# A change to a kernel

A Trainium2 kernel in raw Bass. Each change is traced through the code before it is run; then its result is given, and at the end why.

## The inputs

From the reference program:

~~~python
D_MODEL = 1024
BATCH = 1
SEQ = 256
DEPTH = 2
D_MIX = D_MODEL
HEAD_DIM = 64
A_HEADS = 6
A_DIM = A_HEADS * HEAD_DIM
IDX_HEADS = 4
IDX_DIM = 64
TOPK_MAX = 256
Q_BLOCK = 128
B_HEADS = 6
B_DK = 64
B_DV = 64
B_DIM = B_HEADS * B_DV
HGRN_CHUNK = 64
C_GROUPS = 4
C_DIM = D_MIX - A_DIM - B_DIM
C_GROUP_DIM = C_DIM // C_GROUPS
C_CHUNK = 128
ROPE_THETA = 10000.0
F_DENSE = 2816
N_EXPERTS = 8
TOP_K = 2
F_EXPERT = 3584
N_DENSE = (DEPTH + 1) // 2
N_MOE = DEPTH // 2
EPS = 1e-6
IN_WIDTHS = (A_DIM, HEAD_DIM, HEAD_DIM, IDX_HEADS * IDX_DIM, IDX_DIM, IDX_HEADS, B_HEADS * B_DK, B_HEADS * B_DK, B_HEADS * B_DV, B_HEADS * B_DV, 2 * C_DIM)
IN_DIM = sum(IN_WIDTHS)
NSA_HEADS = 6
NSA_KV_GROUPS = 2
NSA_REP = NSA_HEADS // NSA_KV_GROUPS
N_BRANCH = 3
CMP_LEN = 32
CMP_STRIDE = 16
CMP_HIDDEN = 2 * HEAD_DIM
SEL_BLOCK = 64
SEL_TOP_N = 16
WINDOW = 512
NSA_Q_BLOCK = 32
MLA_HEADS = 5
MLA_Q_RANK = 256
MLA_KV_RANK = 128
MLA_NOPE_DIM = 64
MLA_ROPE_DIM = 32
MLA_V_DIM = 64
def setup_inputs(seed=0):
    out = dict(first_inputs(seed))
    for name, value in second_inputs(seed + 1).items():
        if name != "x":
            out[name + "_2"] = value
    return out
def setup_inputs(seed=0):
    import zlib
    import numpy as np
    out = dict(_drawn_inputs(seed))
    spreads = {}
    factors = {'hgrn_out_norm': 5.238,
     'gmlp_vnorm_g': 7.005,
     'gmlp_vnorm_b': 5.12,
     'gmlp_b_s': 7.888,
     'ln1_gain_2': 2.981,
     'cmp_pos_k_2': 8.0,
     'cmp_pos_v_2': 11.847,
     'mla_q_norm_2': 8.0,
     'mla_kv_norm_2': 8.0,
     'ret_gn_gain_2': 6.437,
     'ln2_gain_2': 4.414}
    for name, (base, spread) in spreads.items():
        noise = np.random.default_rng([zlib.crc32(name.encode()), seed]).standard_normal(out[name].shape)
        drawn = base * np.exp(spread * noise) if base else spread * noise
        out[name] = __import__('jax').numpy.asarray(drawn.astype(out[name].dtype))
    for name, factor in factors.items():
        out[name] = (out[name] * factor).astype(out[name].dtype)
    return out
~~~

## The kernel

This version passes the check below. Parts that the changes do not touch are left out, as marked.

~~~python
from contextlib import ExitStack
import numpy as np
import concourse.bass as bass
from concourse import mybir
F32 = mybir.dt.float32
I32 = mybir.dt.int32
ALU = mybir.AluOpType
ACT = mybir.ActivationFunctionType
AX = mybir.AxisListType.X
P = 128
S = 256
D = 1024
KD = D // P
DEPTH = 2
HD = 64
# ... lines 16 to 22 left out
NB = S // C
NCMP = 15
CONST = {}
def constants():
    parts = []
    eye = np.eye(P, dtype=np.float32)
    row = np.arange(P)[:, None]
# ... lines 30 to 43 left out
    def turn(heads, at, half):
        m = np.zeros((P, P), np.float32)
        for h in heads:
            for d in range(half):
                a, b = h + at + d, h + at + half + d
# ... lines 49 to 51 left out
    add("turn64", turn((0, 64), 0, 32))
    add("turn16", turn((0, 64), 0, 8))
    add("turn32", turn((0,), 64, 16))
    def rates(theta, dim, heads, at, width=P):
# ... lines 56 to 70 left out
    decay = np.zeros((P, 5, 384), np.float64)
    for h in range(5):
# ... lines 73 to 75 left out
        decay[:, h, :S] = np.where(i >= j, np.exp(np.maximum(i - j, 0) * g), 0.0)
        decay[:, h, S:] = decay[:, h, :P]
    CONST["decay"] = decay.reshape(P, -1).astype(np.float32)
# ... lines 79 to 85 left out
DECAY = CONST.pop("decay")
VEC, VEC_LOADS = {}, []
def vector_rows():
    at = [0, 0, 0]
    for tile, name, rows in ((0, "c", 8), (0, "g_norm_mix", 16), (0, "g_norm_ffn", 16), (0, "g_final", 8),
                             (0, "ln1_gain_2", 16), (0, "ln2_gain_2", 16), (0, "final_gain_2", 8),
                             (0, "mla_q_norm_2", 4), (0, "mla_kv_norm_2", 2), (0, "hgrn_lb_logits", 6),
                             (1, "b_ada", 96), (2, "cmp_pos_k_2", 32), (2, "cmp_pos_v_2", 32)):
# ... lines 94 to 96 left out
    for name, rows in (("onorm", 2), ("ret_gain", 6)):
# ... lines 98 to 119 left out
def stream_items():
    before = [("ada", 0, i) for i in range(4)]
    experts, after = [], []
    for layer in range(DEPTH):
        out = before
        for i in IN1_ORDER:
            if i == 5:
                out += [("ada", 0, 4), ("ada", 0, 5)] * (layer == 0) + [("gmlp", layer)]
            out.append(("in1", layer, i))
        if layer == 0:
            out += [("ada", 0, 6), ("ada", 0, 7), ("ada", 0, 8), ("ada", 0, 9)]
        out += [("out1", layer, h) for h in range(2)]
        if layer == 0:
# ... lines 133 to 138 left out
                out += [("ada", *DENSE_ADA[i]) for i, step in enumerate(DENSE_ADA_AT) if step == n + 2 * D_UNITS]
    before.append(("router",))
    n = len(EXPERT_GROUPS)
    for g in range(n):
        experts += expert_items("egate", g) + expert_items("eup", g)
        if g:
# ... lines 145 to 152 stand in the diff
                after += [(kind, layer, i), (kind + "room", layer, i)]
    assert len(experts) % SLOTS == 0
    return before, experts, after
BEFORE, EXPERTS, AFTER = stream_items()
FIRST_EXPERT = len(BEFORE)
FIRST_AFTER = FIRST_EXPERT + NE * len(EXPERTS)
# ... lines 159 to 164 left out
    def up(self, engine, *name):
        self.last[engine] = self.last.get(engine, 0) + 1
        if name:
            assert (engine, *name) not in self.names, name
            self.names[(engine, *name)] = self.last[engine]
        return 1
    def at(self, engine, *name):
        if self.known is None:
            return 1
        return self.known[(engine, *name)]
    def now(self, engine):
        return self.last[engine]
def program(nc, given, out, known, stop=None, dumps=None):
    count = Counts(known)
    up, at, now = count.up, count.at, count.now
    with ExitStack() as ctx:
# ... lines 181 to 198 left out
        acc = ctx.enter_context(nc.psum_tensor("acc", [P, 4, 512], F32))
# ... lines 200 to 222 left out
        pe_done, act_done = sem("pe_done"), sem("act_done")
        dve_done, pool_done = sem("dve_done"), sem("pool_done")
# ... lines 225 to 251 left out
        def note(n, item):
            kind = item[0]
            if kind == "decay" or (kind == "ada" and item[1:] >= (0, ADA_BY_PE)):
# ... lines 255 to 283 left out
        def loads(item):
# ... lines 285 to 302 left out
            if kind in ("out1", "out2"):
# ... lines 304 to 331 left out
            if kind == "decay":
                return [(s[:, 0:5 * 384], g["decay"])]
            if kind == "router":
                return [(s[:, 0:64].rearrange("p (k e) -> p k e", k=KD), by_rows(g["moe_w_router"][0]))]
            if kind == "cmp":
# ... lines 337 to 340 left out
            if kind == "mla":
# ... lines 342 to 372 left out
        FIRST = slice(CONST["ident"][0], CONST["ones"][0] + P)
        REST = slice(2 * P, CONSTS.shape[1])
# ... lines 375 to 377 left out
        for half in range(2):
            vec_loads.append((vec_rows[r:r + 2, t, half * HD:(half + 1) * HD], g["hgrn_out_norm"]))
# ... lines 380 to 441 left out
        T0, T1 = slice(0, P), slice(P, S)
# ... lines 443 to 510 left out
        def tables_dve(dve):
# ... lines 512 to 520 left out
            for part in TWO_PI_PARTS:
                settle(dve, "dve", dve_done)
                for i in range(4):
                    dve.scalar_tensor_tensor(ang[:, i, :], turns[:, i, :], -float(part), ang[:, i, :], ALU.mult, ALU.add)\
# ... lines 525 to 535 left out
        def ada_vec_pe(pe, i, bank, bank_read):
# ... lines 537 to 545 left out
            for later in range(2):
                for q in range(4):
                    k = 2 * q + later
                    mm = pe.matmul(acc[32 * q:32 * q + 32, bank, :], weights[:, k, :], w[:, k, :], start=not later, stop=bool(later),
                                   skip_group_check=True)
# ... lines 551 to 556 left out
        def ada_sum_pe(pe, i, place, place_read):
# ... lines 558 to 560 left out
            for j in range(4):
                mm = pe.matmul(place[:, j:j + 1], part_sum[i % 2][:, j * P:(j + 1) * P], ones[:, 0:1], start=True, stop=True,
                               skip_group_check=True)
# ... lines 564 to 634 left out
        def keep_busy_pe(pe, n, bank=acc):
# ... lines 636 to 748 left out
        def rope_tile_pe(pe, tag, entry, bank, bank_read, tile_ready):
            name, tile, turn, tab, p0, rows = entry
# ... lines 751 to 755 left out
        def rope_tile_dve(dve, tag, i, entry, bank, tile_ready):
            name, tile, turn, tab, p0, rows = entry
# ... lines 758 to 773 left out
        def outproj_first_pe(pe, item, h, ms, ks):
            w = w_cols(item, 512)
            pe.wait_ge(*landing(item))
            for m in ms:
                for k in ks:
                    pe.matmul(accv[:, 4 * h + m, :], w[:, k, m * P:(m + 1) * P], mixT[:, k, :],
                              start=(k == ks[0] and m % 2 == 0), stop=False, skip_group_check=True)
        def outproj_more_pe(pe, item, h, ms, ks):
            w = w_cols(item, 512)
            for m in ms:
                for k in ks:
                    pe.matmul(accv[:, 4 * h + m, :], w[:, k, m * P:(m + 1) * P], mixT[:, k, :], start=False, stop=False, skip_group_check=True)
        def outproj_last_pe(pe, tag, item, h, ks):
            w = w_cols(item, 512)
            for m in range(4):
                for k in ks:
                    mm = pe.matmul(accv[:, 4 * h + m, :], w[:, k, m * P:(m + 1) * P], mixT[:, k, :],
                                   start=False, stop=(k == ks[-1]), skip_group_check=True)
# ... lines 792 to 805 left out
        Z = lambda o, *shape: carve(SCR, o, *shape)
# ... lines 807 to 813 left out
        def spans(kind):
            return ((0, 15), (16, 31)) if kind == "cmp" else ((0, P), (P, 384))
# ... lines 816 to 830 left out
        def att_turn_pe(pe, tag, u, b):
# ... lines 832 to 834 left out
            if b["kind"] == "cmp":
                for t, (lo, hi) in enumerate(spans("cmp")):
# ... lines 837 to 841 left out
        def att_value_pe(pe, tag, pair, branches):
# ... lines 843 to 849 left out
            for t in range(2):
                for u in pair:
                    b = branches[u]
                    o, probs = head_sum(b), a_probT[tag[0]][u % 2]
                    if b["kind"] == "cmp":
                        if t == 0:
                            mm = pe.matmul(o[:, 0:S], b["v"](0), probs[0:15, 0:S], start=b["opens"], stop=b["last"], skip_group_check=True)
                            mm.then_inc(pe_done, up("pe", "value", tag, u))
                    elif t == 0:
                        pe.matmul(o[:, 0:S], b["v"](0), probs[:, 0:S], start=b["opens"], stop=False, skip_group_check=True)
                    else:
                        mm = pe.matmul(o[:, P:S], b["v"](1), probs[:, S:S + P], start=False, stop=b["last"], skip_group_check=True)
# ... lines 862 to 875 left out
        def att_dve(dve, tag, branches, beside=lambda u: None):
# ... lines 877 to 888 left out
            def probs(u, b):
                dve.wait_ge(act_done, at("act", "exp", tag, u))
                if b["kind"] == "cmp":
                    for t, (lo, hi) in enumerate(spans("cmp")):
# ... lines 893 to 924 left out
        def att_act(act, tag, branches, beside=lambda u: None):
# ... lines 926 to 934 left out
            for u, b in enumerate(branches):
# ... lines 936 to 941 left out
                if b["kind"] == "cmp":
# ... lines 943 to 952 left out
        def plan1(l):
# ... lines 954 to 962 left out
            plan += [(f"iw{t}", items[1], f"t{t}", cols(1, 320, 4 + HD), 4 + HD, 0,
                      [(s_iw[:, t, :], ACT.Copy, 0.5, slice(0, 4)), (s_v[:, t, :], ACT.Copy, 1.0, slice(4, 4 + HD))]) for t in range(2)]
# ... lines 965 to 976 left out
        def index_pe(pe, l, pair):
# ... lines 978 to 982 left out
            for part in range(2):
                for h in (2 * pair, 2 * pair + 1):
                    p0 = HD * (h % 2)
                    q, k = s_iq[p0:p0 + HD, h // 2, :], s_ik[p0:p0 + HD, 0, :]
                    if part == 0:
# ... lines 988 to 1049 left out
        def gmlp_mix_pe(pe, l):
# ... lines 1051 to 1053 left out
            for j in range(2):
                for n in range(2):
                    for p in range(2):
                        i, p0 = 2 * j + p, HD * p
                        o = acc[p0:p0 + HD, j, n * P:(n + 1) * P]
                        pe.matmul(o, c_v[:, n, i * HD:(i + 1) * HD], wsT[:, i, :], start=(n == 0), stop=False, skip_group_check=True)
                for p in range(2):
                    i, p0 = 2 * j + p, HD * p
                    mm = pe.matmul(acc[p0:p0 + HD, j, 0:S].rearrange("p (n t) -> p n t", n=2), ones[0:1, 0:HD],
                                   bs[:, i * P:(i + 1) * P].unsqueeze(1).broadcast_to([1, 2, P]), start=False, stop=True,
                                   skip_group_check=True)
# ... lines 1065 to 1110 left out
        r_state = [flat_h[:, 0:1024].rearrange("p (v b) -> p v b", b=NB), flat_h[:, 1024:2048].rearrange("p (v b) -> p v b", b=NB),
                   Z(3840, HD, NB)]
        r_kT, r_squares = Z(7568, 6, P), Z(1536, 3, S)
        r_pick = [Z(o, 4, HD) for o in (5888, 6144, 6400, 4352, 10640, 10896, 11152, 1536, 1792, 2048, 7184, 4608)]
        r_root = stat[:, 112:124]
        r_whole = stat[:, 64:64 + NP3].rearrange("p (a b) -> p a b", b=NB)
        SCAN = HD // 2
        r_wide = [Z(512 * a, SCAN, NB) for a in range(3)]
# ... lines 1119 to 1121 left out
        def band_psum(j, half):
            n = C - j
            return wrk[:, 2 * (j % 2) + half, 0:24 * n]
# ... lines 1125 to 1131 left out
        def band_pe(pe, l, j):
# ... lines 1133 to 1138 left out
            for half in range(2):
                mm = pe.matmul(band_psum(j, half), headsum, r_qw[j % 2][:, 24 * n * half:24 * n * (half + 1)],
# ... lines 1141 to 1145 left out
            for a in range(3):
                for t in range(2):
                    mm = pe.transpose(accv[:, a, t * P:(t + 1) * P], r_kdec[:, a, t * P:(t + 1) * P], ident)
            mm.then_inc(pe_done, up("pe", "k turned", l))
        def kv_pe(pe, l, a):
            if a == 0:
                pe.wait_ge(act_done, at("act", "kT", l))
# ... lines 1153 to 1185 stand in the diff
                    mm = pe.matmul(accv[rows, 4 + a, b * C:(b + 1) * C], r_state[a][rows, :, b - 1],
                                   r_p[rows, a, b * C:(b + 1) * C], start=True, stop=True, skip_group_check=True)
            mm.then_inc(pe_done, up("pe", "inter", l, a))
        def head_sums_pe(pe, l):
            pe.wait_ge(act_done, at("act", "o squares", l))
            for t in range(2):
                for a in range(3):
                    mm = pe.matmul(wrk[:, 0, 6 * t + 2 * a:6 * t + 2 * a + 2], r_squares[:, a, t * P:(t + 1) * P], headsum[:, 0:P:HD],
                                   start=True, stop=True, skip_group_check=True)
            mm.then_inc(pe_done, up("pe", "o sums", l))
        def head_roots_pe(pe, l):
            pe.wait_ge(dve_done, at("dve", "o roots", l))
            for a in range(3):
                for t in range(2):
                    for h in range(2):
                        n = 6 * t + 2 * a + h
                        mm = pe.matmul(wrk[HD * h:HD * (h + 1), 1 + a // 2, (a % 2) * S + t * P:(a % 2) * S + (t + 1) * P],
                                       r_root[:, n:n + 1].broadcast_to([P, HD]), ident, start=True, stop=True, skip_group_check=True)
# ... lines 1204 to 1207 left out
        def block_keys_act(act, l, j):
            act.wait_ge(dve_done, at("dve", "w", l, j))
            act.activation(grid(r_kdec)[:, :, C - 1 - j:C - j], grid(r_w[j % 2])[:, :, C - 1:C], ACT.Copy)\
               .then_inc(act_done, up("act", "kdec", l) if j == C - 1 else up("act", "kdec part", l, j))
        def turned_keys_act(act, l):
            act.wait_ge(pe_done, at("pe", "k turned", l))
            act.activation(r_kT.rearrange("p (a t) d -> p a (t d)", t=2), accv[:, 0:3, :], ACT.Copy).then_inc(act_done, up("act", "kT", l))
# ... lines 1215 to 1229 left out
        def weigh_dve(dve, l, j):
            f, q, p = grid(b_f), grid(b_q), grid(r_p)
            n, qw = band(j)
            if j:
                settle(dve, "dve", dve_done)
                if j >= 2:
                    dve.wait_ge(act_done, at("act", "kdec part", l, j - 2))
# ... lines 1237 to 1245 left out
        def band_dve(dve, l, j):
# ... lines 1247 to 1254 left out
            for half in range(2):
                dve.tensor_tensor(o[:, 24 * half:24 * half + 24, :], band_psum(j, half).rearrange("p (a c) -> p a c", c=n),
                                  v[:, 24 * half:24 * half + 24, 0:n], ALU.mult)\
                   .then_inc(dve_done, up("dve", "band", l, j) if half else up("dve"))
# ... lines 1259 to 1269 left out
        def picks_pool(pool, l, a):
# ... lines 1271 to 1273 left out
            elif a == 1:
                pool.wait_ge(dve_done, at("dve", "band end", l))
            for n in range(4 * a, 4 * a + 4):
                h, t = n % 4 // 2, n % 2
                pool.tensor_tensor(r_pick[n], K("blocks4").unsqueeze(2).broadcast_to([P, 4, HD]),
# ... lines 1279 to 1291 stand in the diff
                dve.tensor_tensor(r_o[:, a, C:S], r_o[:, a, C:S], accv[:, 4 + a, C:S], ALU.add)\
                   .then_inc(dve_done, up("dve", "o", l) if a == 2 else up("dve"))
        def head_norm_dve(dve, l):
            dve.wait_ge(act_done, at("act", "o squares", l))
            settle(dve, "dve", dve_done)
            dve.scalar_tensor_tensor(r_o, r_o, column("onorm", l), b_g, ALU.mult, ALU.mult).then_inc(dve_done, up("dve"))
# ... lines 1298 to 1358 left out
        def dense_rise_pe(pe, n):
# ... lines 1360 to 1363 left out
            for x in UP_ORDER:
# ... lines 1365 to 1369 left out
                for t in range(d_pairs(d_unit(n))):
                    for k in range(4):
                        if n == 0 and t == 0 and x in (1, 2):
                            pe.wait_ge(act_done, at("act", "h", ("ffn", 0), k if x == 1 else 4 + k))
                        mm = pe.matmul(PRODUCT[x][:, t * P:(t + 1) * P], stationary[x][:, k, t * P:(t + 1) * P], moving[x][:, k, :],
                                       start=(k == 0), stop=(k == 3), skip_group_check=True)
# ... lines 1376 to 1380 left out
        def dense_down_pe(pe, g):
# ... lines 1382 to 1387 left out
            for m in range(KD):
                if g == 0 and m % 2 == 0:
                    pe.wait_ge(d_combined, 7 * (D_RISES - 1) + LAST_READ[(6, 7, 3, 4)[m // 2]])
                for j in range(n // P):
                    mm = pe.matmul(accv[:, m, :], w[:, j, m * P:(m + 1) * P], DENSE_TILES[:, 4 * g + j, :],
                                   start=(g == 0 and j == 0 and m % 2 == 0), stop=(last and j == n // P - 1), skip_group_check=True)
# ... lines 1394 to 1546 left out
        def step1_pe(pe, l, step):
# ... lines 1548 to 1558 left out
            elif kind == "a":
                ada_vec_pe(pe, int(name), bank, bank_read)
            elif kind == "s":
# ... lines 1562 to 1565 left out
        def step1_act(act, l, step):
# ... lines 1567 to 1575 left out
            elif kind == "a":
# ... lines 1577 to 1579 left out
        def step1_dve(dve, l, step):
# ... lines 1581 to 1585 left out
            elif kind == "s":
# ... lines 1587 to 1638 left out
        def block1_act(act, l):
# ... lines 1640 to 1654 left out
                    index_act(act, l, INDEXED_BEHIND[step])
            for j in range(C):
                block_keys_act(act, l, j)
                for step in BESIDE_BANDS[l].get(j, ()):
                    step1_act(act, l, step)
                if j == STATS_AT:
# ... lines 1661 to 1668 stand in the diff
            head_squares_act(act, l)
            norm_act(act, ("ffn", l), residual_of(("mix", l)), gain_col(2 * l + 1), mod_col(l, 24),
                     None, [(dve_done, at("dve", "gain", l, 1))])
        def block1_dve(dve, l):
            tag = ("1", l)
            norm_dve(dve, ("mix", l))
# ... lines 1675 to 1690 left out
            for j in range(C):
# ... lines 1692 to 1701 left out
                    gmlp_norm_dve(dve, l)
                if j == WS_TURNED_AT:
                    gmlp_turned_dve(dve, l)
                if j == WS_MIXED_AT:
                    gmlp_out_dve(dve, l)
                topk_rounds_dve(dve, ROUNDS_BEHIND.get(j, 0))
# ... lines 1708 to 1718 stand in the diff
                gain_dve(dve, 0, 1)
            head_norm_dve(dve, l)
            if l == 0:
                d_weight_sums_dve(dve, 0)
            residual_dve(dve, ("mix", l), mod_col(l, 16), out_waits(tag, out_items("out1", l)))
            norm_dve(dve, ("ffn", l))
# ... lines 1725 to 1770 left out
        def tile_columns(g, j):
            if tiles_of(g) == 4:
                return slice(j * P, (j + 1) * P)
            return slice(2 * P * (j // 2) + j % 2, 2 * P * (j // 2) + 2 * P, 2)
# ... lines 1775 to 1778 left out
        def route_pe(pe):
            pe.wait_ge(*landing(("router",)))
            wr = slot_of(("router",))[:, 0:64].rearrange("p (k e) -> p k e", k=KD)
            for k in range(KD):
                pe.wait_ge(act_done, at("act", "h", ("ffn", 1), k))
                if k:
                    for t in range(2):
                        mm = pe.transpose(flat_acc[:, t * D + (k - 1) * P:t * D + k * P], hT[:, k - 1, t * P:(t + 1) * P], ident)
                    if k == 4:
                        mm.then_inc(pe_done, up("pe", "h half turned"))
                for t in range(2):
                    mm = pe.matmul(wrk[:, 3, t * NE:(t + 1) * NE], hT[:, k, t * P:(t + 1) * P], wr[:, k, :],
                                   start=(k == 0 and t == 0), stop=(k == KD - 1), skip_group_check=True)
# ... lines 1792 to 1802 left out
        def route_act(act):
            by_token = flat_acc.rearrange("p (t d) -> p t d", t=2)
            act.wait_ge(pe_done, at("pe", "h half turned"))
# ... lines 1806 to 1811 left out
        def route_dve(dve):
# ... lines 1813 to 1815 left out
            for t in range(2):
                own = m_logit[:, t, :].unsqueeze(2).broadcast_to([P, NE, NE])
                other = m_logit[:, t, :].unsqueeze(1).broadcast_to([P, NE, NE])
                dve.tensor_tensor(m_cmp[t], other, own, ALU.is_gt).then_inc(dve_done, up("dve"))
                dve.tensor_tensor(m_cmp[2 + t], other, own, ALU.is_equal).then_inc(dve_done, up("dve"))
            settle(dve, "dve", dve_done)
            for t in range(2):
                dve.tensor_tensor(m_cmp[2 + t], m_cmp[2 + t], K("before").rearrange("p (a b) -> p a b", a=NE), ALU.mult)\
# ... lines 1824 to 1868 left out
        def order_dve(dve):
            key = m_count
            own = key.unsqueeze(2).broadcast_to([P, NE, NE])
            other = key.unsqueeze(1).broadcast_to([P, NE, NE])
            dve.tensor_tensor(o_more, other, own, ALU.is_gt).then_inc(ordered, 1)
            dve.tensor_tensor(o_same, other, own, ALU.is_equal).then_inc(ordered, 1)
            dve.wait_ge(ordered, 2)
            dve.tensor_tensor(o_same, o_same, K("before").rearrange("p (a b) -> p a b", a=NE), ALU.mult).then_inc(ordered, 1)
# ... lines 1877 to 1909 left out
        def experts_any_pe(pe):
# ... lines 1911 to 1916 left out
            def rise(e, g, width):
# ... lines 1918 to 1920 left out
                for j in range(tiles_of(g)):
                    i = first_tile(g) + j
                    pe.wait_ge(ffn_act, e * UP_TILES + (base + i - 3))
                    for kind, lo in (("egate", 0), ("eup", S)):
# ... lines 1925 to 1931 left out
                        elif j == tiles_of(g) - 1:
# ... lines 1933 to 1935 left out
            def fall(e, g, blocks):
# ... lines 1937 to 1944 left out
                for item in expert_items("edown", g):
                    arrive(e, item)
                    w = expert_rows(item)
                    for b in range(blocks):
                        for n in range(2):
                            for j in range(4):
                                mm = pe.matmul(acc[:, 2 * b + n, :], E_ACT[g % 2][:, 4 * item[2] + j, b * P:(b + 1) * P],
                                               w[:, j, n * 512:(n + 1) * 512], start=(g == 0 and item[2] == 0 and j == 0),
                                               stop=(g == n_groups - 1 and j == 3), skip_group_check=True)
# ... lines 1954 to 2046 left out
        def rows_at(e, half):
            return slice(half * LIGHT, half * LIGHT + LIGHT)
        def quarter(c):
            return slice(c * THIRTY, c * THIRTY + THIRTY)
# ... lines 2051 to 2070 left out
        def experts_few_pe(pe):
# ... lines 2072 to 2083 left out
            def rise(e, g):
                for kind, lo in (("egate", GATE_AT), ("eup", UP_AT)):
                    banks_read(e, g, kind)
                    for item in expert_items(kind, g):
                        arrive(e, item)
                        w = expert_cols(item)
                        for k, at_ in item_ks(item):
                            for c in range(EXPERT_GROUPS[g][1] // 512):
                                mm = pe.matmul(flat_wrk[:, lo + c * 512:lo + (c + 1) * 512], hT[:, k, 0:P], w[:, at_, c * 512:(c + 1) * 512],
                                               start=(k == 0), stop=(k == KD - 1), skip_group_check=True)
                        mm.then_inc(freed_by_pe, 1)
            def rise_light(e, g):
                n2, n4 = half_width(g), quarter_width(g)
                for kind, lo in (("egate", GATE_AT), ("eup", UP_AT)):
                    banks_read(e, g, kind)
                    for item in expert_items(kind, g):
                        arrive(e, item)
                        w = expert_cols(item)
                        def halves():
                            for k, at_ in item_ks(item):
                                for h in range(2):
                                    mm = pe.matmul(flat_wrk[h * HD:h * HD + HD, lo:lo + n2], hT[:, k, 0:HD], w[:, at_, h * n2:(h + 1) * n2],
                                                   start=(k == 0), stop=(k == KD - 1), skip_group_check=True)
                            return mm
                        def quarters():
                            for k, at_ in item_ks(item):
                                for c in range(4):
                                    mm = pe.matmul(flat_wrk[quarter(c), lo + n2:lo + n2 + n4], hT[:, k, LIGHT:MIDDLE],
                                                   w[:, at_, c * n4:(c + 1) * n4], start=(k == 0 and n2 == 512), stop=(k == KD - 1),
                                                   skip_group_check=True)
# ... lines 2114 to 2123 left out
            def turn_columns(e, g, c):
                if tiles_of(g) == 4:
                    return slice(c * P, (c + 1) * P)
                return slice(2 * P * (c // 2) + c % 2, 2 * P * (c // 2) + 2 * P, 2)
# ... lines 2128 to 2133 left out
            def fall(e, g):
                pe.wait_ge(light_ready, thin_slice(e, g) + 1)
                for item in expert_items("edown", g):
                    arrive(e, item)
                    w = expert_rows(item)
                    for h in range(2):
                        for j in range(4):
                            at_ = (4 * item[2] + j) * P
                            mm = pe.matmul(acc[:, h, :], H_TURNED[:, g % 2, at_:at_ + P], w[:, j, h * 512:(h + 1) * 512],
                                           start=(g == 0 and item[2] == 0 and j == 0), stop=(g == E_LAST and j == 3), skip_group_check=True)
                    mm.then_inc(freed_by_pe, 1)
            def fall_light(e, g):
# ... lines 2146 to 2148 left out
                for item in expert_items("edown", g):
                    arrive(e, item)
                    w = expert_rows(item)
                    def halves():
                        for j in range(4):
                            n = 4 * item[2] + j
                            at_ = (n % per_half) * P + (n // per_half) * HD
                            for h in range(2):
                                mm = pe.matmul(acc[h * HD:h * HD + HD, 0, :], turned[:, at_:at_ + HD], w[:, j, h * 512:(h + 1) * 512],
                                               start=(g == 0 and n == 0), stop=(g == E_LAST and j == 3), skip_group_check=True)
                        return mm
                    def quarters():
                        for j in range(4):
                            n = 4 * item[2] + j
                            at_ = half_width(g) + (n % per_quarter) * P + (n // per_quarter) * THIRTY
                            for c in range(4):
                                mm = pe.matmul(acc[quarter(c), 1, 0:S], turned[:, at_:at_ + THIRTY], w[:, j, c * S:(c + 1) * S],
                                               start=(g == 0 and n == 0), stop=(g == E_LAST and j == 3), skip_group_check=True)
# ... lines 2167 to 2169 left out
                    elif item[2] == 0:
# ... lines 2171 to 2179 left out
            def scatter_half(e, half):
                if thin(e):
                    for i in range(2):
                        for d in range(2):
                            rows, at_ = rows_at(e, d), (2 * half + i) * P
# ... lines 2185 to 2188 left out
                        for d in range(2) if middle(e) else ():
                            rows, at_ = quarter(2 * d + half), 512 + i * P
# ... lines 2191 to 2194 left out
                else:
                    for i in range(4):
                        at_ = (4 * half + i) * P
# ... lines 2198 to 2243 left out
        def experts_few_act(act):
# ... lines 2245 to 2269 left out
            for e in range(NE):
# ... lines 2271 to 2274 left out
                wide = 512 if light(e) else 512 + S if middle(e) else D
                act.activation(m_rows[:, 0, 0:wide], flat_acc[:, 0:wide], ACT.Copy)\
                   .then_inc(*((rows_ready, 1) if e + 1 < NE else (last_rows, 1)))
        def experts_few_dve(dve):
# ... lines 2279 to 2293 left out
            def share(e, half):
                dve.wait_ge(scattered, 2 * (2 * e - 1 + half))
                if thin(e - 1):
                    y, more = (v.rearrange("p (d i) t -> p d i t", d=2) for v in (y_sum[:, :, :], moved_out))
                    y = y[:, :, 2 * half:2 * half + 2]
                else:
                    y, more = y_sum[:, 4 * half:4 * half + 4, :], moved_out
# ... lines 2301 to 2368 left out
        def plan2(l):
# ... lines 2370 to 2385 left out
            plan += [(f"nvw{t}", items[2], f"t{t}", cols(2, 0, P + 18), P + 18, 0,
                      [(n_vw[:, t, :], ACT.Copy, 1.0, slice(0, P)), (n_gate[:, t, :], ACT.Sigmoid, 1.0, slice(P, P + 18))]) for t in range(2)]
            plan += [tile(f"cq{j}", 2, 146 + P * j, l_cq[:, j, :]) for j in range(2)]
            plan += [tile("ckv", 3, 0, l_ckv[:, 0, :]), tile("kpe", 3, 128, l_kpe[:, 0, :], m=HD, p0=HD)]
# ... lines 2390 to 2394 left out
        def rope2(l):
# ... lines 2396 to 2398 left out
            plan += [("kpe", l_kpe[64:96, 0, :], "turn32", 3, 64, 32)]
# ... lines 2400 to 2405 left out
        def cmp_blocks(src):
            for g_ in range(2):
                v = src[HD * g_:HD * g_ + HD, 0, :].rearrange("p (c b) -> p b c", b=16)
                for par in range(2):
                    for later in range(2):
                        yield (slice(HD * par, HD * par + HD), slice(8 * later, 8 * later + 8), slice(15 * g_, 15 * g_ + 15),
# ... lines 2412 to 2430 left out
        def cmp_parts_act(act, l, bank):
            act.wait_ge(freed_by_pe, freeing(("cmp", l)))
# ... lines 2433 to 2442 left out
        def cmp_hidden_pe(pe, l, bank, bank_read):
            w1 = slot_of(("cmp", l)).rearrange("p (a j h) -> p a j h", a=2, j=16)
            pe.wait_ge(*landing(("cmp", l)))
            pe.wait_ge(dve_done, at("dve", "blocks", l))
            pe.wait_ge(*bank_read)
            for turn in range(4):
                for a in range(2):
                    for q in range(4):
                        j = 4 * turn + q
                        mm = pe.matmul(acc[32 * q:32 * q + 32, bank, a * P:(a + 1) * P], n_blk[:, a, j, :], w1[:, a, j, :],
                                       start=(turn == 0 and a == 0), stop=(turn == 3), skip_group_check=True)
# ... lines 2454 to 2460 left out
        def cmp_out_pe(pe, l, bank, bank_read):
            w2 = slot_of(("mla", l))[:, 1600:1728]
            pe.wait_ge(*landing(("mla", l)))
# ... lines 2464 to 2471 left out
        def mla_entries(l):
            s = slot_of(("mla", l))
# ... lines 2474 to 2506 left out
            dve.scalar_tensor_tensor(l_ckv[:, 0, :], l_ckv[:, 0, :], column("mla_kv_norm_2", l), l_tmp[:, S:2 * S],
                                     ALU.mult, ALU.mult).then_inc(dve_done, up("dve", "latents", l))
        def shared_key_act(act, l):
            act.wait_ge(dve_done, at("dve", "rope", ("2", l), "kpe"))
            for h in range(5):
                act.activation(l_k[h][64:96, :], l_kpe[64:96, 0, :], ACT.Copy).then_inc(act_done, up("act", "kpe", l) if h == 4 else up("act"))
# ... lines 2513 to 2522 stand in the diff
            plan = rope_mla(l) if name[0] == "m" else rope2(l)
            i = [entry[0] for entry in plan].index(name)
            if name[0] == "m":
                return ("mla", l), i, plan[i], (act_done, at("act", "mla", l, name))
            return ("2", l), i, plan[i], (act_done, at("act", "proj", ("2", l), name))
        def step_read(l, n):
# ... lines 2529 to 2531 left out
            if kind == "m":
                return act_done, at("act", "mla", l, name)
# ... lines 2534 to 2538 left out
        def step_pe(pe, l, n):
# ... lines 2540 to 2548 left out
            elif kind == "r":
                tag, i, entry, ready = rope_step(l, name)
                rope_tile_pe(pe, tag, entry, bank, bank_read, ready)
            elif kind == "sums":
                latent_sums_pe(pe, l, bank, bank_read)
            elif kind == "c":
                {"parts": cmp_hidden_pe, "join": cmp_join_pe, "out": cmp_out_pe}[name](pe, l, bank, bank_read)
            else:
# ... lines 2557 to 2564 left out
                else:
                    mm.then_inc(pe_done, up("pe", "mla", l, name))
        def step_act(act, l, n):
# ... lines 2568 to 2574 left out
            elif kind == "m":
                entries = mla_entries(l)
                _, m, width, parts, place = [entry for entry in entries if entry[0] == name][0]
                if name == entries[-1][0]:
                    act.wait_ge(freed_by_pe, freeing(("mla", l)))
                else:
                    act.wait_ge(pe_done, at("pe", "mla", l, name))
                act.activation(place, acc[0:m, 2 + n % 2, 0:width], ACT.Copy).then_inc(act_done, up("act", "mla", l, name))
            elif kind == "c":
                {"parts": cmp_parts_act, "join": cmp_gelu_act, "out": cmp_act}[name](act, l, 2 + n % 2)
        def step_dve(dve, l, n):
# ... lines 2586 to 2589 left out
            elif kind == "sums":
# ... lines 2591 to 2594 left out
        def branches2(l):
            out = []
            order = [(i, br) for half in ((0, 1), (2,)) for br in (1, 2) for i in half] + [(i, 0) for i in range(3)]
            for i, br, g_ in [(i, br, g_) for i, br in order for g_ in range(2)]:
                h, kind = 3 * g_ + i, ("cmp", "slc", "win")[br]
                rows = slice(HD * g_, HD * g_ + HD)
# ... lines 2601 to 2607 left out
                out.append(dict(q=q, k=k, v=v, mask=K("cmp_hide") if br == 0 else K("causal"), kind="cmp" if br == 0 else "causal",
# ... lines 2609 to 2615 left out
            for h in range(5):
                p0 = HD * (h % 2)
                out.append(dict(q=l_q[0:96, h, :], k=l_k[h][0:96, :], v=lambda t, h=h: l_v[:, t, HD * h:HD * h + HD],
# ... lines 2619 to 2621 left out
                                ready=[(act_done, at("act", "mla", l, f"mk{h}")), (dve_done, at("dve", "rope", ("mla", l), f"mq{h}"))],
                                v_ready=[(act_done, at("act", "mla", l, "mv1"))] if h == 0 else []))
            return out
        t_a = a_prob["2"] + a_score["2"]
        UPPER = slice(HD, P)
# ... lines 2627 to 2629 left out
        def ret_pe(pe, l):
# ... lines 2631 to 2633 left out
            def scores(heads):
                for part in range(2):
                    for h in heads:
                        j, p0 = ret_at(h)
                        q, k = t_q[p0:p0 + HD, j, :], t_k[p0:p0 + HD, j, :]
                        if part == 0:
# ... lines 2640 to 2645 left out
            def values(heads):
                if 4 in heads:
                    pe.wait_ge(*free_of(PLACE[("decay", l)]))
                else:
                    pe.wait_ge(dve_done, at("dve", "decayed", l, heads[-1]))
                for part in range(2):
                    for h in heads:
                        j, p0 = ret_at(h)
                        v, a = t_v[:, part, HD * h:HD * h + HD], t_a[h % 4]
                        if part == 0:
                            pe.matmul(acc[p0:p0 + HD, j, 0:S], v, a[:, 0:S], start=True, stop=False, skip_group_check=True)
                        else:
                            pe.matmul(acc[p0:p0 + HD, j, P:S], v, a[:, S:384], start=False, stop=True, skip_group_check=True)\
# ... lines 2659 to 2669 left out
            items = out_items("out2", l)
# ... lines 2671 to 2678 left out
        def ret_act(act, l):
            act.wait_ge(act_done, at("act", "proj", ("2", l), "rg2"))
# ... lines 2681 to 2691 left out
        def ret_dve(dve, l):
            decay = slot_of(("decay", l))[:, 0:5 * 384].rearrange("p (h n) -> p h n", h=5)
            dve.wait_ge(*landing(("decay", l)))
            for h in range(5):
# ... lines 2696 to 2698 left out
                ins = dve.tensor_tensor(t_a[h % 4], wrk[:, h % 4, 0:384], decay[:, h, :], ALU.mult)
# ... lines 2700 to 2703 left out
            parts = ((UPPER, slice(0, 1), wrk[UPPER, 2:3, 0:S]),
                     (slice(0, P), slice(1, 3), wrk[:, 3, :].rearrange("p (a t) -> p a t", a=2)))
# ... lines 2706 to 2721 left out
            for j in range(3):
                rows = UPPER if j == 0 else slice(0, P)
# ... lines 2724 to 2775 left out
        def rise_fast_pe(pe, l, i):
# ... lines 2777 to 2783 left out
            for o, x in enumerate(UP_ORDER):
# ... lines 2785 to 2794 left out
                for t in range(2):
                    for k in range(4):
                        if i == 0 and t == 0 and x in (1, 2):
                            pe.wait_ge(act_done, at("act", "h", ("mlp", l), k if x == 1 else 4 + k))
                        mm = pe.matmul(up_region(x)[:, t * P:(t + 1) * P], stationary[x][:, k, t * P:(t + 1) * P], moving[x][:, k, :],
                                       start=(k == 0), stop=(k == 3), skip_group_check=True)
# ... lines 2801 to 2803 left out
        def fall_fast_pe(pe, l, i):
# ... lines 2805 to 2814 left out
            for x in LAST_ORDER if last else UP_ORDER:
# ... lines 2816 to 2827 left out
                for t in range(2):
                    for m in range(4):
                        mm = pe.matmul(PRODUCT[x][:, m * P:(m + 1) * P], stationary[x][:, t, m, :], moving[x][:, t, :],
                                       start=(i == 0 and t == 0 and m == 0), stop=(last and t == 1), skip_group_check=True)
# ... lines 2832 to 2853 left out
        def weight_sums_dve(dve, l, n):
# ... lines 2855 to 2863 left out
            for out_, a, b, wait in ((t1, raw[0, 1], raw[0, 0], 0), (t3, raw[1, 1], raw[0, 1], 0), (t2, raw[1, 1], t1, 1), (t4, raw[1, 0], t2, 3)):
                if wait:
                    dve.wait_ge(weights_summed, weights_at(l, n, wait))
                for part in parts:
                    ins = dve.tensor_tensor(part(out_), part(a), part(b), ALU.subtract)
# ... lines 2869 to 2892 left out
        def combine_dve(dve, l, i):
# ... lines 2894 to 2898 left out
            own = combined_at(l, i)
# ... lines 2900 to 2908 left out
            dve.wait_ge(combined, own + 2)
# ... lines 2910 to 2912 left out
            dve.wait_ge(combined, own + 4)
# ... lines 2914 to 2918 left out
            dve.wait_ge(combined, own + 7)
# ... lines 2920 to 3010 left out
        def block2_dve(dve, l):
# ... lines 3012 to 3030 left out
            residual_dve(dve, ("out2", l), None, out_waits(tag, out_items("out2", l)))
# ... lines 3032 to 3158 left out
~~~

## The check

Each version is built for the chip and then run in the instruction-level simulator with its race detector on. The run must end, and the outputs must be finite and agree with the reference within bounds. A version can fail by a data race, a semaphore race, a deadlock, NaN or inf, wrong values, a read of memory that it has not written, or a refusal by the build. The simulator fills memory that was never written with NaN and refuses most reads of bytes that still belong to an earlier tile. The race detector takes semaphore waits and drains, with what follows from them, as order. Queue order serves between TensorE's matmuls and transposes, except in the row-tile case below; on another engine it does not order a compute instruction's write after an earlier compute instruction's read, whatever the distance. It also counts as data races, when nothing orders them, two engines on one PSUM bank and 32-partition quadrant, reads included; two matmuls from different row tiles of one tiling mode into one bank and quadrant; and two Pool instructions in which different Q7 cores both read or both write the same 16 partitions, the cores being counted from each operand's start partition. A wait on an engine's compute instruction covers its earlier compute instructions. Most reads of SBUF or PSUM bytes last written under another tensor's name are refused, padding included.

## Change 1, to the kernel above

~~~diff
--- before.py
+++ after.py
@@ -145,8 +145,8 @@
             experts += expert_items("edown", g - 1)
     experts += expert_items("edown", n - 1)
     for layer in range(DEPTH):
-        after += [("in2", layer, i) for i in range(3)] + [("cmp", layer)] + [("in2", layer, i) for i in range(3, 6)]
-        after += [("mla", layer), ("in2", layer, 6), ("decay", layer)] + [("out2", layer, h) for h in range(2)]
+        after += [("in2", layer, i) for i in range(3)] + [("cmp", layer)] + [("in2", layer, i) for i in range(3, 5)]
+        after += [("mla", layer), ("in2", layer, 5), ("in2", layer, 6), ("decay", layer)] + [("out2", layer, h) for h in range(2)]
         n = D_FF // 512
         for kind in ("sup", "sdown"):
             for i in range(n):
@@ -1153,33 +1153,30 @@
                 for b in range(2, 4):
                     pe.wait_ge(*bank1_read(l, len(steps1(l)), b))
             else:
-                pe.wait_ge(act_done, at("act", "kv", l, a - 1))
+                pe.wait_ge(dve_done, at("dve", "states", l, a - 1, 1))
             pe.wait_ge(pool_done, at("pool", "pick", l, 4 * a + 3))
-            for t in range(2):
-                for turn in range(2):
-                    for h in range(2):
-                        r = HD * ((h + turn) % 2)
-                        mm = pe.matmul(acc[HD * h:HD * h + HD, 2 + r // HD, S * t:S * t + S], r_kT[r:r + HD, 2 * a + t, HD * h:HD * h + HD],
-                                       r_pick[4 * a + 2 * h + t][r:r + HD].rearrange("p b v -> p (b v)"), start=True, stop=True,
-                                       skip_group_check=True)
-            mm.then_inc(pe_done, up("pe", "kv", l, a))
-        def kv_act(act, l, a):
-            if a == 2:
-                act.wait_ge(dve_done, at("dve", "c out", l, 1))
-            act.wait_ge(pe_done, at("pe", "kv", l, a))
-            by_half = r_state[a].rearrange("p v (t r b) -> p r t b v", t=2, r=2)
-            for r in range(2):
-                act.activation(by_half[:, r], acc[:, 2 + r, :].rearrange("p (t b v) -> p t b v", t=2, v=HD), ACT.Copy)\
-                   .then_inc(act_done, up("act", "kv", l, a) if r else up("act"))
+            for turn in range(2):
+                if turn:
+                    pe.wait_ge(pe_done, at("pe", "kv half", l, a))
+                for t in range(2):
+                    for r in range(2):
+                        i = (r + turn) % 2
+                        own = acc[:, 2 + i, :].rearrange("p (v t r b) -> p t r v b", t=2, r=2, b=4)
+                        rows = slice(HD * r, HD * r + HD)
+                        for h in range(2):
+                            mm = pe.matmul(own[HD * h:HD * h + HD, t, r], r_kT[rows, 2 * a + t, HD * h:HD * h + HD],
+                                           r_pick[4 * a + 2 * h + t][rows, :, SCAN * i:SCAN * (i + 1)].rearrange("p b v -> p v b"),
+                                           start=True, stop=True, skip_group_check=True)
+                mm.then_inc(pe_done, up("pe", "kv" if turn else "kv half", l, a))
         def wide_decays_pool(pool, l):
             pool.wait_ge(dve_done, at("dve", "whole", l))
             pool.wait_ge(act_done, at("act", "kdec", l))
             for a in range(3):
                 pool.tensor_copy(r_wide[a], r_whole[:, a, :].unsqueeze(1).broadcast_to([P, SCAN, NB])).then_inc(pool_done, up("pool", "wide", l, a))
         def inter_pe(pe, l, a):
-            pe.wait_ge(dve_done, at("dve", "states", l, a))
+            pe.wait_ge(dve_done, at("dve", "states", l, a, 1))
             if a == 0:
-                pe.wait_ge(act_done, at("act", "kv", l, 2))
+                pe.wait_ge(dve_done, at("dve", "states", l, 2, 1))
             for b in range(1, NB):
                 for h in range(2):
                     rows = slice(HD * h, HD * h + HD)
@@ -1279,13 +1276,13 @@
                                    b_i[:, t, (2 * a + h) * HD:(2 * a + h + 1) * HD].unsqueeze(1).broadcast_to([P, 4, HD]),
                                    ALU.mult).then_inc(pool_done, up("pool", "pick", l, n))
         def states_dve(dve, l, a):
-            dve.wait_ge(act_done, at("act", "kv", l, a))
             dve.wait_ge(pool_done, at("pool", "wide", l, a))
+            dve.wait_ge(pe_done, at("pe", "kv", l, a))
             wide = r_wide[a].rearrange("p v b -> p (v b)")
             for i in range(HD // SCAN):
                 part = r_state[a][:, SCAN * i:SCAN * (i + 1), :].rearrange("p v b -> p (v b)")
-                dve.tensor_tensor_scan(part, wide, part, 0.0, ALU.mult, ALU.add)\
-                   .then_inc(dve_done, up("dve", "states", l, a) if i == HD // SCAN - 1 else up("dve"))
+                dve.tensor_tensor_scan(part, wide, acc[:, 2 + i, :], 0.0, ALU.mult, ALU.add)\
+                   .then_inc(dve_done, up("dve", "states", l, a, i))
         def head_sum_dve(dve, l):
             for a in range(3):
                 dve.wait_ge(pe_done, at("pe", "inter", l, max(a, 1)))
@@ -1661,8 +1658,6 @@
                     root_act(act, at("dve", "cv variance", l), ("cv root", l), stat[:, 20:22])
             turned_keys_act(act, l)
             def beside(u):
-                if u < 3:
-                    kv_act(act, l, u)
                 for step in BESIDE_UNITS[l][u]:
                     step1_act(act, l, step)
             att_act(act, tag, branches1(l), beside)
@@ -1708,11 +1703,11 @@
                 if j == MASK_AT:
                     topk_mask_dve(dve, l)
             def beside(u):
+                if u < 3:
+                    states_dve(dve, l, u)
                 for step in BESIDE_UNITS[l][u]:
                     step1_dve(dve, l, step)
-                if 2 <= u < 5:
-                    states_dve(dve, l, u - 2)
-                elif u == 5:
+                if u == 5:
                     head_sum_dve(dve, l)
             att_dve(dve, tag, branches1(l), beside)
             if l == 0:
@@ -2513,10 +2508,10 @@
         STEPS_FIRST = ("p nq0", "p nks", "p nvw0", "r nq0", "p nvw1", "r nks", "p nq1")
         BESIDE = (("p nkw", "r nq1"), ("p nvs0", "r nkw", "p nvs1"), ("p nkc",), ("p nq2", "r nkc"), ("p nvc", "r nq2"),
                   ("p cq0",), ("p cq1", "c parts"), ("p ckv", "c join"), ("p kpe", "c out"), ("p rq1", "sums"),
-                  ("p rq2", "r kpe"), ("p rk1", "r rq0"), ("p rk2", "m mq0"), ("p rk0", "m mq1", "r mq0"),
-                  ("m mq2", "m mk0", "r mq1"), ("p rv0", "m mq3", "m mk1", "r mq2"), ("p rv1", "m mq4", "m mk2", "r mq3"),
-                  ("m mk3", "m mk4", "r mq4", "r rq1"), ("p rg1", "m mv0", "m mv1"), ("r rq2", "r rk1"), ("p rg2",),
-                  ("r rk2",), ("r rk0",))
+                  ("p rq2", "r kpe"), ("p rk1", "r rq0"), ("m mq0", "m mq1", "m mk0", "r rq1"), ("p rk2", "r mq0"),
+                  ("m mq2", "m mk1", "m mk2", "r mq1"), ("p rk0", "r mq2"), ("m mq3", "m mk3", "m mk4", "r rq2"),
+                  ("m mq4", "m mv0", "m mv1", "r mq3"), ("p rv0", "r mq4"), ("p rv1", "r rk1"), ("p rg1", "r rk2"),
+                  ("p rg2", "r rk0"))
         STEPS = STEPS_FIRST + tuple(step for steps in BESIDE for step in steps)
         BESIDE_IT = {"kpe": "rq0", "rk0": "rg0"}
         def rope_step(l, name):
~~~

### Trace

1. Hunks in order.
   - Stream: `("in2", layer, 5)` moves behind `("mla", layer)`. Ring slots, landings and freeing counts are touched.
   - `kv_pe`: new loops over acc banks 2 and 3, a new "kv half" count on `pe_done`, and a wait on DVE "states" in place of ACT "kv". `kv_act` goes.
   - `inter_pe`: waits renamed to `("states", l, a, 1)`.
   - `states_dve`: the scan reads PSUM `acc[:, 2 + i, :]` directly, and each half is named.
   - `block1_act` and `block1_dve`: `kv_act` removed; `states_dve(u)` at units 0 to 2, ahead of the steps.
   - `BESIDE`: block 2 steps reordered.

2. Shapes in `kv_pe`. `acc[:, 2 + i, :]` is 512 columns seen as `(v t r b)` with t=2, r=2, b=4, so v=32. `own[64 rows, t, r]` is [64, 32, 4] with strides 16 and 1. The moving operand `r_pick[...][rows, :, SCAN*i:SCAN*(i+1)]` is [64, 4, 32], rearranged to [64, 32, 4]. Both give 128 columns inside one 2 KiB bank, and the stationary operand is [64, 64]. The values are fp32, which suits a PSUM output. The shapes agree.

3. Is every column written before the scan? Turn 0: r=0 gives i=0 (bank 2), r=1 gives i=1 (bank 3). Turn 1: r=0 gives bank 3, r=1 gives bank 2. With t in 0..1 and h in 0..1, both banks receive all (t, r) blocks on both 64-partition halves. Every matmul has `start=True, stop=True`; the Trainium skill's PSUM page states that such a start clears bits over the bank, not data, and nothing accumulates here. So the blocks survive each other.

4. Could two row tiles meet in one bank? r selects the row tile through `r_kT[rows, ...]`. Inside one turn r=0 uses only one bank and r=1 the other. Between turns they swap, and this is where a conflict would lie. `pe.wait_ge(pe_done, at("pe", "kv half", l, a))` stands before turn 1, and the increment sits on the last turn 0 matmul (t=1, r=1, h=1). By the check's rule that wait covers earlier PE instructions. At a=1, turn 0 swaps again (r=0 back to bank 2); `pe.wait_ge(dve_done, at("dve", "states", l, a - 1, 1))` follows the scan, which followed `("pe", "kv", l, 0)`. At a=2 the same holds with states 1. For a=0 the `bank1_read` waits for b=2,3 stand above.

5. PSUM reads against writes. `states_dve(a)` waits `("pe", "kv", l, a)`, the turn 1 increment, before reading both banks. PE returns to them only after the i=1 scan, which covers i=0. `inter_pe` writes `accv[:, 4 + a]`, that is acc banks 2 and 3, and at a=0 waits for states 2 half 1. No engine overlaps there.

6. The scan operands. `wide` is SBUF, 32×16 = 512 columns; `acc[:, 2 + i, :]` is the single PSUM tensor input; the output is SBUF, 512 contiguous columns. The skill's PSUM page allows VectorE one PSUM tensor input. The order of blocks (t, r, b) within each v matches the old `by_half` layout, and v half i goes to `SCAN*i`. The recurrence is unchanged.

7. Removed waits: `kv_act` held `("dve", "c out", l, 1)` at a=2. DVE now writes `r_state[2]` itself, and queue order does not order a write after an earlier DVE read. At a=2 DVE waits for kv 2, PE kv 2 waited for states 1, and states 1 was issued after `gmlp_out_dve` in the band loop. The path PE to DVE therefore carries the order.

8. `r_state[2]` is `Z(3840, 64, 16)`, columns 3840 to 4863. It overlaps `r_pick[3]` (4352) and `r_pick[11]` (4608), both inside the half i=1. Does the scan overwrite a pick still wanted? Pick 11 is read by kv a=2, and DVE waits for its final count, not for "kv half". Pick 3 belongs to a=0. For `r_state[0]` and `[1]` in `flat_h`, the write follows PE's kv, hence PE's earlier reads of hT. `r_wide` ends at 1536, where a pick begins, so it overlaps none.

9. Deadlock in block 1? DVE at unit 0 waits for pool wide 0 and PE kv 0. Wide needs "whole" and ACT "kdec", both from the bands. Picks: the printed `a == 1` wait is for "band end", also before attention. kv 0 needs ACT kT, which is issued before `att_act`. kv 1 needs states 0, issued at DVE unit 0. The place of `kv_pe` in PE's unit loop, and whether `bank1_read` can name a DVE step of unit 0, are in lines left out. The printed lines close no cycle.

10. Names: "states" with an index is unique per (l, a, i), "kv half" per (l, a). The printed users of ACT "kv" and the old "states" name are all replaced.

11. Stream order against freeing. The mla slot's last reader is the final entry, mv1. The new order is mq0, mq1, mk0, then mq2, mk1, mk2, then mq3, mk3, mk4, then mq4, mv0, mv1; "c out" is earlier too. Then rv0, rv1, then rg1, rg2. rk0 precedes mv1. Old order had rv1 before mv1 before rg2, as the old stream had 5, mla, 6. If rv lies in item 5, as that order suggests, the new one has mla, 5, 6 and PE frees in that order. The mapping of items is left out, but stream and steps move together.

12. Step list: the same p, m and r steps occur once each, and each r comes after its p or m: mq4 in group 17 and its rope in 18, rk0 in 15 and its rope in 21. Order inside each rope tag is unchanged. `BESIDE` has 22 groups where it had 23, against 18 + 5 = 23 units. A bare index with the unit would fail at u=22; the line that indexes it is left out, so this stays a residual risk.

13. MLA readiness, with units 18 to 22: r mq0 in group 13, mq1 in 14, mq2 in 15, mq3 in 17, mq4 in 18; mk4 in 16, mv1 in 17. Each comes before its unit, with head 4 four groups ahead. No later step is needed by an earlier unit in the printed lines.

14. Weighing: no certain fault found. The riskiest new access is the turn 1 write of a bank by the other row tile, closed by the "kv half" wait; next is the scan over `r_state[2]`, closed by the wait for PE kv 2. Remaining doubts are the shorter `BESIDE`, and a cycle through unseen PE placement. A pass is forecast.

Verdict before the run: it passes the check (chance of passing: 75 in 100).

### Result

The version passed the check. It also gave the right result on a Trainium2 chip.

## Why change 1 passed

A near version failed with a data race:

~~~text
PsumBankConflict: PSUM bank conflict (core 0): PE WRITE(acc) and the earlier PE WRITE(acc) both use PSUM bank 2, partitions 0-31, and nothing orders them: the earlier instruction is PE instruction #372 and engine PE is only synchronized with PE instructions through #367. PSUM collision: two Tensor Engine matmuls from different row tiles (stationary operands at SBUF partitions 0 and 64, tiling mode 64x64) write the same PSUM bank quadrant (partitions 0-63 and 0-63) without ordering. The PE array runs different row tiles of one tiling mode concurrently; on trn2 this is NRT error 1004 (PSUM_COLLISION) at 4 or more fp32 columns per matmul and silently wrong sums at 1-2 columns.
[cut]
~~~

From that version to this one (the hunks that bear on the fault; one other is left out):

~~~diff
--- before.py
+++ after.py
@@ -1153,17 +1153,20 @@
                 for b in range(2, 4):
                     pe.wait_ge(*bank1_read(l, len(steps1(l)), b))
+            else:
+                pe.wait_ge(dve_done, at("dve", "states", l, a - 1, 1))
             pe.wait_ge(pool_done, at("pool", "pick", l, 4 * a + 3))
-            for i in range(2):
-                own = acc[:, 2 + i, :].rearrange("p (v t r b) -> p t r v b", t=2, r=2, b=4)
-                if a:
-                    pe.wait_ge(dve_done, at("dve", "states", l, a - 1, i))
+            for turn in range(2):
+                if turn:
+                    pe.wait_ge(pe_done, at("pe", "kv half", l, a))
                 for t in range(2):
-                    for turn in range(2):
+                    for r in range(2):
+                        i = (r + turn) % 2
+                        own = acc[:, 2 + i, :].rearrange("p (v t r b) -> p t r v b", t=2, r=2, b=4)
+                        rows = slice(HD * r, HD * r + HD)
                         for h in range(2):
-                            r = HD * ((h + turn) % 2)
-                            mm = pe.matmul(own[HD * h:HD * h + HD, t, r // HD], r_kT[r:r + HD, 2 * a + t, HD * h:HD * h + HD],
-                                           r_pick[4 * a + 2 * h + t][r:r + HD, :, SCAN * i:SCAN * (i + 1)].rearrange("p b v -> p v b"),
+                            mm = pe.matmul(own[HD * h:HD * h + HD, t, r], r_kT[rows, 2 * a + t, HD * h:HD * h + HD],
+                                           r_pick[4 * a + 2 * h + t][rows, :, SCAN * i:SCAN * (i + 1)].rearrange("p b v -> p v b"),
                                            start=True, stop=True, skip_group_check=True)
-                mm.then_inc(pe_done, up("pe", "kv", l, a, i))
+                mm.then_inc(pe_done, up("pe", "kv" if turn else "kv half", l, a))
         def wide_decays_pool(pool, l):
             pool.wait_ge(dve_done, at("dve", "whole", l))
~~~

The easiest place to break was bank ownership in `kv_pe`. Each half `i` of the states' inputs is written to one PSUM bank, `acc[:, 2 + i, :]`, yet its columns come from both row tiles, since `rows = slice(HD * r, HD * r + HD)` starts the stationary operand at partition 0 or 64. The rule comes from the check and the message, and the Trainium skill's PSUM page agrees: matmuls of different row tiles of one tiling mode must not write one bank and quadrant unordered, and queue order does not serve there.

Here `i = (r + turn) % 2` gives each row tile a bank of its own within a turn. `pe.wait_ge(pe_done, at("pe", "kv half", l, a))` orders the swap, and `("states", l, a - 1, 1)` orders the swap back at the next `a`.

The near version fixed `i` outside and ran `r = HD * ((h + turn) % 2)` inside. With `i` = 0 and `h` = 0, turn 0 used `r` = 0 and turn 1 used `r` = 64, both into bank 2, partitions 0-63, with no wait between. That is likely the reported pair: bank 2, operands at 0 and 64. The kernel before the change escaped through `acc[HD * h:HD * h + HD, 2 + r // HD, ...]`, one bank per row tile.

The trace in hindsight. Step 4 decided it: it found the row-tile swap between turns and closed it with the "kv half" wait. Step 3's recount of the blocks holds, as do step 8's columns 3840 to 4863 and step 12's 22 groups, 23 before, and 23 units. Step 1 is loose in one place: in `inter_pe` only the first wait was renamed, while the one under `a == 0` moved from ACT "kv" to DVE `("states", l, 2, 1)`, as step 5 says. The pass settles, for the simulator, the doubts of steps 9 and 12: no cycle through the unseen place of `kv_pe`, and no failure from indexing the shorter `BESIDE`. Step 11 rested on a guess about which stream item holds rv. Step 7 took `gmlp_out_dve` as the source of "c out", and step 8 took hT as what lies under `flat_h`; the printed lines show neither.

To carry over. When a change lets matmuls with stationary operands at different start partitions fill one PSUM bank, list bank, quadrant, row tile and tiling mode for each loop trip, and look for a semaphore wait or an explicit drain wherever the row tile changes within a bank and quadrant between matmuls of one tiling mode.
